# A change to a kernel

A Trainium2 kernel in Tile. Each change is traced through the code before it is run; then its result is given, and at the end why.

## The inputs

From the reference program:

~~~python
D_MODEL = 1024
BATCH = 1
SEQ = 256
DEPTH = 1
GRID_W = 64
CTX_LEN = 256
N_MIXERS = 3
MIX_SHORTCONV = 0
MIX_HYENA = 1
MIX_ATTN = 2
CONV_W = 3
EPS = 1e-6
HY_ORDER = 2
HY_EMB = 33
HY_BANDS = (HY_EMB - 1) // 2
HY_FILTER_HIDDEN = 64
HY_FAST_DECAY = 0.3
HY_SLOW_DECAY = 1.5
HY_TARGET = 1e-2
HEAD_DIM = 128
N_Q_HEADS = D_MODEL // HEAD_DIM
N_KV_HEADS = 2
Q_PER_KV = N_Q_HEADS // N_KV_HEADS
AXIS_DIM = HEAD_DIM // 2
ROPE_THETA = 10000.0
Q_BLOCK = 128
N_EXPERTS = 16
EC_CAPACITY_FACTOR = 2
D_EXPERT = D_MODEL
POOL_WIDTH = D_MODEL // 2
POOL_WINDOWS = (2, 4, 8, 16)
POOL_GROUPS = len(POOL_WINDOWS)
POOL_GROUP_DIM = POOL_WIDTH // POOL_GROUPS
HEAD_DIM_2 = 64
ATTN_WIDTH = D_MODEL - POOL_WIDTH
ATTN_HEADS = ATTN_WIDTH // HEAD_DIM_2
MIX_WIDTH = POOL_WIDTH + ATTN_WIDTH
MOBA_BLOCK = 256
MOBA_TOPK = 3
Q_CHUNK = 128
MEM_LEN = 256
XATTN_HEADS = 4
XATTN_HEAD_DIM = D_MODEL // XATTN_HEADS
D_FF = 2816
CONV_WIDTH = 3
_drawn_inputs = setup_inputs
def setup_inputs(seed=0):
    out = dict(first_inputs(seed))
    for name, value in second_inputs(seed + 1).items():
        if name != "x":
            out[name + "_2"] = value
    return out
def setup_inputs(seed=0):
    import zlib
    import numpy as np
    out = dict(_drawn_inputs(seed))
    spreads = {}
    factors = {'ada_b': 3.322,
     'norm_g': 3.599,
     'q_norm_g_2': 5.714,
     'k_norm_g_2': 5.043,
     'norm_xattn_g_2': 5.977,
     'norm_mem_g_2': 4.188,
     'xq_norm_g_2': 5.873,
     'xk_norm_g_2': 6.696,
     'conv_b_2': 64.0,
     'pool_scale_2': 8.0,
     'norm_ffn_g_2': 8.0}
    for name, (base, spread) in spreads.items():
        noise = np.random.default_rng([zlib.crc32(name.encode()), seed]).standard_normal(out[name].shape)
        drawn = base * np.exp(spread * noise) if base else spread * noise
        out[name] = jnp.asarray(drawn.astype(out[name].dtype))
    for name, factor in factors.items():
        out[name] = (out[name] * factor).astype(out[name].dtype)
    return out
~~~

## The kernel

This version passes the check below. Parts that the changes do not touch are left out, as marked.

~~~python
from contextlib import ExitStack
import concourse.bass as bass
import concourse.tile as tile
from concourse import mybir
from concourse._compat import with_exitstack
from concourse.bass import ds, ts
F32 = mybir.dt.float32
F32R = mybir.dt.float32r
BF16 = mybir.dt.bfloat16
AF = mybir.ActivationFunctionType
ALU = mybir.AluOpType
AX = mybir.AxisListType
PSUM = bass.MemoryType.PSUM
P = 128
S = 256
D = 1024
KT = D // P
NE = 16
CAP = 32
DFF = 2816
NF = DFF // P
EPS = 1e-6
POOL_WINDOWS = (2, 4, 8, 16)
VECS = [
# ... lines 25 to 38 left out
VOFF = {}
# ... lines 40 to 43 left out
NVEC = _n
COFF = {"ident": 0, "iota": 128, "cos": 160, "sin": 288, "inv": 416, "mask": 480}
NCONST = 608
class Pipe:
    def __init__(self, lag):
        self.lag = lag
        self.q = []
        self.due = []
    def add(self, prep, pe, post=None):
        got = prep() if prep else None
        self.q.append([pe, post, got])
        if len(self.q) > 1:
            self._ready(self.q[-2])
        while len(self.q) > self.lag:
            self._pop()
    def _ready(self, e):
        if e[2] is not None and e[2][-1] is not None:
            e[2][-1]()
            e[2] = (*e[2][:-1], None)
    def job(self, fn, *a):
        self.add(None, lambda: fn(*a))
    def later(self, n, fn, *a):
        self.due.append([n, fn, a])
    def _pop(self):
# ... lines 68 to 79 left out
        for d in due:
            if d[0] <= 0:
                d[1](*d[2])
    def flush(self):
        while self.q:
            self._pop()
        while self.due:
            due, self.due = self.due, []
            for d in due:
                d[1](*d[2])
@with_exitstack
def dit_blocks_kernel(
# ... lines 92 to 113 left out
    outT: bass.AP,
    dbg=None,
):
    nc = tc.nc
    mm = nc.tensor.matmul
    ctx.enter_context(tc.manual_schedule())
    cp = ctx.enter_context(tc.tile_pool(name="cp", bufs=1))
    wr = ctx.enter_context(tc.tile_pool(name="wr", bufs=5))
    sp = ctx.enter_context(tc.tile_pool(name="sp", bufs=3))
    pacc = ctx.enter_context(tc.tile_pool(name="pacc", bufs=4, space=PSUM))
    pb = ctx.enter_context(tc.tile_pool(name="pb", bufs=4, space=PSUM))
    sm = ctx.enter_context(tc.tile_pool(name="sm", bufs=2))
    pipe = Pipe(3)
    vec = cp.tile([P, NVEC], F32, name="vec")
    nc.scalar.dma_start(vec, vecs)
    resid = cp.tile([P, KT, S], F32, name="resid")
    nc.sync.dma_start(resid, xT)
    con = cp.tile([P, 480], F32, name="con")
    nc.scalar.dma_start(con, consts[:, 0:480])
    poolw = cp.tile([P, 4, P], F32, name="poolw")
    qkg = cp.tile([P, 4, 64], F32, name="qkg")
    def V(name, i=0, n=1):
        o = VOFF[name] + i
        return vec[:, o : o + n]
    def C(name, n, i=0):
        o = COFF[name] + i
        return con[:, o : o + n]
    gg = cp.tile([P, 2], F32, name="gg")
    nc.gpsimd.tensor_mul(gg, V("xq_norm_g_2", 0, 2), V("xk_norm_g_2", 0, 2))
    ident = C("ident", P)
    ones = cp.tile([P, 1], F32, name="ones")
    nc.gpsimd.memset(ones, 1.0)
    half = cp.tile([P, 16], F32, name="half")
    nc.gpsimd.memset(half, -0.5)
    identb = cp.tile([P, P], BF16, name="identb")
    nc.gpsimd.tensor_copy(identb, ident)
    maskb = cp.tile([P, P], BF16, name="maskb")
    def actA(n):
        return cp.tile([P, 2, KT, S], F32R, tag="actA", name=n)
    def actB(n):
        return cp.tile([P, 2, KT, S], F32R, tag="actB", name=n)
    def f(ap):
        return ap.bitcast(F32)
    uid = [0]
    def nm(s):
        uid[0] += 1
        return f"{s}_{uid[0]}"
    extra = []
    nload = [0]
    def load(src, pieces=1, cols=False):
        nload[0] += 1
        pool = extra[0] if extra and nload[0] % 6 == 0 else wr
        t = pool.tile([P, 4096], F32, tag=f"w_{pool.name}", name=nm("w"))
        t = t.rearrange("p (a b) -> p a b", b=src.shape[2])[:, 0 : src.shape[1]]
        n = src.shape[2 if cols else 1] // pieces
        for i in range(pieces):
            sl = (slice(None), slice(None), ts(i, n)) if cols else (slice(None), ts(i, n))
            nc.sync.dma_start(t[sl], src[sl])
        return t
    def load_cols(w, c0, pieces=1, cols=False):
        return load(w[:, c0 : c0 + 512].rearrange("(k p) n -> p k n", p=P), pieces, cols)
    def load_rows(w, r0, n=512, pieces=1):
        return load(w[r0 : r0 + n, :].rearrange("(k p) n -> p k n", p=P), pieces)
    def split_w(wap):
        a, b = wap.shape[1], wap.shape[2]
        hi = sp.tile([P, a, b], F32R, tag="whi", name=nm("whi"), bufs=4)
        lo = sp.tile([P, a, b], F32R, tag="wlo", name=nm("wlo"))
        nc.scalar.copy(hi, wap)
        return hi, lo, lambda: nc.vector.tensor_sub(lo, wap, f(hi))
    def bank(pool, n="b"):
        return pool.tile([P, 512], F32, tag=pool.name, name=nm(n))
    def products(ps, hi, lo, act, ks, k0, first, last, **kw):
        for part in (ks[:-1], ks[-1:]):
            for k in part:
                mm(ps, hi[:, k], act[:, 0, k0 + k], start=(first and k == ks[0]), stop=False, **kw)
                mm(ps, hi[:, k], act[:, 1, k0 + k], start=False, stop=False, **kw)
            for k in part:
                mm(ps, lo[:, k], act[:, 0, k0 + k], start=False, stop=(last and k == ks[-1]), **kw)
    def proj_chan(w, act, post, pool=None):
        pool = pool or pb
        box = []
        def pe(hi, lo):
            box.append(bank(pool)[:, 0:S])
            products(box[0], hi, lo, act, range(KT), 0, True, True)
        pipe.add(lambda: split_w(w), pe, lambda: post(box[0]))
    def proj_part(w, act, banks, ms, k0, post=None):
        n = w.shape[1]
        out = lambda m: banks[m % 4][:, ts(m // 4, S)]
        def pe(hi, lo):
            for i, m in enumerate(ms):
                products(
                    out(m), hi[:, :, ts(i, P)], lo[:, :, ts(i, P)], act, range(n), k0, k0 == 0 and m < 4, k0 + n == KT, skip_group_check=True
                )
        def fin():
            for m in ms:
                post(m, out(m))
        pipe.add(lambda: split_w(w), pe, fin if post else None)
    def proj_tok(w, act, post, pool=None):
        pool = pool or pb
        pss = []
        def piece(k2):
            def pe(hi, lo):
                if k2 == 0:
                    pss.extend(bank(pool) for _ in range(2))
                for i in range(2):
                    k = 2 * k2 + i
                    for t in range(2):
                        mm(pss[t], act[:, 0, k, ts(t, P)], hi[:, i], start=(k == 0), stop=False)
                        mm(pss[t], act[:, 1, k, ts(t, P)], hi[:, i], start=False, stop=False)
                for i in range(2):
                    k = 2 * k2 + i
                    for t in range(2):
                        mm(pss[t], act[:, 0, k, ts(t, P)], lo[:, i], start=False, stop=(k == KT - 1))
            def fin():
                if k2 == KT // 2 - 1:
                    for t in range(2):
                        post(t, pss[t])
            pipe.add(lambda: split_w(w[:, 2 * k2 : 2 * k2 + 2]), pe, fin)
        return [lambda k2=k2: piece(k2) for k2 in range(KT // 2)]
    def square(src):
        sq = sm.tile([P, S], F32, tag="sq", name=nm("sq"))
        nc.scalar.activation(sq, src, AF.Square)
        return sq
    def add_square(total, src, first):
        if first:
            nc.scalar.activation(total, src, AF.Square)
        else:
            nc.gpsimd.tensor_add(total, total, square(src))
    def sum_sq(ssp, sq, first=True, last=True):
        for t in range(2):
            mm(ssp[:, t : t + 1], sq[:, ts(t, P)], ones, start=(first and t == 0), stop=last, skip_group_check=True)
    def rstd_of(ss, scale, n):
        a = sm.tile([P, n], F32, tag=f"rs_a{n}", name=nm("rsa"))
        nc.vector.tensor_scalar(a, ss, scale, EPS, ALU.mult, ALU.add)
        r = sm.tile([P, n], F32, tag=f"rs_r{n}", name=nm("rsr"))
        nc.gpsimd.tensor_tensor(r, a, half[:, 0:n], ALU.pow)
        return r
    def bcast_cols(ps, r):
        for t in range(2):
            mm(ps[:, ts(t, P)], r[:, t : t + 1].to_broadcast([P, P]), ident, start=True, stop=True)
    def rstd_bcast(r):
        ps = bank(pb)
        bcast_cols(ps[:, 0:S], r)
        rb = sm.tile([P, S], F32, tag="rb", name=nm("rb"))
        nc.vector.tensor_copy(rb, ps[:, 0:S])
        return rb
    def split_act(act, k, src):
        nc.scalar.copy(act[:, 0, k], src)
        nc.vector.tensor_sub(act[:, 1, k], src, f(act[:, 0, k]))
    def split_scaled(act, k, src, col):
        nc.scalar.activation(act[:, 0, k], src, AF.Copy, scale=col)
        def low():
            nc.vector.scalar_tensor_tensor(act[:, 1, k], src, col, f(act[:, 0, k]), ALU.mult, ALU.subtract)
        return low
    mcol = cp.tile([P, 48], F32, name="mcol")
    siluc = cp.tile([P, 8], F32, name="siluc")
    nc.scalar.activation(siluc, V("c", 0, 8), AF.Silu)
    SH1, SC1, G1, SH2, SC2, G2 = (8 * i for i in range(6))
    moe = ctx.enter_context(ExitStack())
    mo = moe.enter_context(tc.tile_pool(name="mo", bufs=1))
    with (
        tc.tile_pool(name="pa", bufs=1) as pa,
        tc.tile_pool(name="pa2", bufs=2) as pa2,
        tc.tile_pool(name="wx", bufs=1) as wx,
    ):
        extra.append(wx)
        def ada_load(g, q, pieces=1):
            return load(ada_w[256 * q : 256 * q + 256, 2048 * g : 2048 * g + 2048].rearrange("(k p) n -> p k n", p=P), pieces)
        ada_ps = {}
        rows = {}
        def ada_piece(g, q, w):
            if q == 0:
                ada_ps[g] = bank(pacc, "ada")
            for i in range(2):
                k = 2 * q + i
# ... lines 289 to 296 left out
            if q == 3:
                rows[g] = pa2.tile([P, 512], F32, tag="rows", name=nm("rows"), bufs=1)
                nc.vector.tensor_copy(rows[g], ada_ps[g])
        def ada_turn(g):
            tp = bank(pacc, "adat")
            for b in range(4):
                nc.tensor.transpose(tp[:, ts(b, P)], rows[g][:, ts(b, P)], ident)
            nc.vector.tensor_add(
                mcol[:, 16 * g : 16 * g + 16].rearrange("p (j b) -> p j b", b=4),
                tp.rearrange("p (b j r) -> p j b r", b=4, j=4)[:, :, :, 0],
                V("ada_b", 16 * g, 16).rearrange("p (j b) -> p j b", b=4),
            )
        w_ada = [ada_load(0, q, 1 + q // 3) for q in range(4)]
        w_c0 = load_cols(sc_w_in, 1024, pieces=4, cols=True)
        mask = pa.tile([P, P], F32, name="mask")
        rtr = pa.tile([P, KT, NE], F32, name="rtr")
        xn = f(actB("xn")[:, 0])
        tot = pa2.tile([P, S], F32, tag="tot", name="tot0")
# ... lines 315 to 319 left out
        ada_piece(0, 1, w_ada[1])
        rb = rstd_bcast(rstd_of(ssp[:, 0:2], 1.0 / D, 2))
        for k in range(KT):
            nc.vector.tensor_mul(xn[:, k], resid[:, k], rb)
        ada_piece(0, 2, w_ada[2])
        ada_piece(0, 3, w_ada[3])
        ada_turn(0)
        gm = pa.tile([P, 8], F32, name="gm1")
        nc.vector.scalar_tensor_tensor(gm, mcol[:, SC1 : SC1 + 8], 1.0, V("norm_g", 0, 8), ALU.add, ALU.mult)
        h = actA("h")
        def norm1():
            tt = {}
            for k in range(KT + 2):
                if k < KT:
                    nc.scalar.activation(h[:, 0, k], xn[:, k], AF.Identity, scale=gm[:, k : k + 1], bias=mcol[:, SH1 + k : SH1 + k + 1])
                    tt[k] = pa2.tile([P, S], F32, tag="ht", name=nm("ht"), bufs=3)
                    nc.gpsimd.tensor_scalar(tt[k], xn[:, k], gm[:, k : k + 1], mcol[:, SH1 + k : SH1 + k + 1], ALU.mult, ALU.add)
                if k >= 2:
                    nc.vector.tensor_sub(h[:, 1, k - 2], tt[k - 2], f(h[:, 0, k - 2]))
# ... lines 339 to 341 left out
        def post_c(m, ps):
            cs[m] = pa2.tile([P, S], F32, tag="c", name=nm("c"), bufs=4)
            nc.scalar.copy(cs[m], ps)
        pads = [pa.tile([P, S + 2], F32, name=f"pad{i}") for i in range(2)]
        for p in pads:
            nc.gpsimd.memset(p[:, 0:1], 0.0)
            nc.gpsimd.memset(p[:, S + 1 : S + 2], 0.0)
        def post_v(m, ps):
            p = pads[m % 2]
            nc.vector.tensor_mul(p[:, 1 : S + 1], cs[m], ps)
            y = pa2.tile([P, S], F32, tag="y", name=nm("y"), bufs=4)
            nc.vector.tensor_scalar_mul(y, p[:, 0:S], V("sc_conv", m))
            for j in range(1, 3):
                nc.vector.scalar_tensor_tensor(y, p[:, j : j + S], V("sc_conv", 8 * j + m), y, ALU.mult, ALU.add)
            ys[m] = y
        def post_b(m, ps):
            if not z:
                z.append(actB("z"))
            zt = pa2.tile([P, S], F32, tag="zt", name=nm("zt"))
            nc.vector.tensor_mul(zt, ys[m], ps)
            split_act(z[0], m, zt)
        gm2 = pa.tile([P, 8], F32, name="gm2")
        rg = pa.tile([P, KT, NE], F32, name="rg")
        lbias = pa.tile([P, NE], F32, name="lbias")
        tot = pa2.tile([P, S], F32, tag="tot", name="tot1")
        psums = {}
        def post_lat(m, ps):
            nc.vector.scalar_tensor_tensor(resid[:, m], ps, mcol[:, G1 + m : G1 + m + 1], resid[:, m], ALU.mult, ALU.add)
            if m < KT - 1:
                add_square(tot, resid[:, m], m == 0)
            else:
                psums["sq"] = square(resid[:, m])
        def lat_logits(m):
            if m == 0:
                psums["lg"] = bank(pacc, "lg")
            for t in range(2):
                mm(
                    psums["lg"][:, ts(t, NE)],
                    resid[:, m, ts(t, P)],
                    rg[:, m],
                    start=(m == 0 and t == 0),
                    stop=(m == KT - 1),
                    skip_group_check=True,
                )
        def router_gain():
            nc.vector.scalar_tensor_tensor(gm2, mcol[:, SC2 : SC2 + 8], 1.0, V("norm_g", 8, 8), ALU.add, ALU.mult)
            nc.vector.tensor_mul(rg, rtr, gm2.rearrange("p (k e) -> p k e", e=1).to_broadcast([P, KT, NE]))
            lb = bank(pacc, "lb")
            for k in range(KT):
                mm(lb[:, 0:NE], mcol[:, SH2 + k : SH2 + k + 1].to_broadcast([P, P]), rtr[:, k], start=(k == 0), stop=(k == KT - 1))
            nc.vector.tensor_copy(lbias, lb[:, 0:NE])
            nc.gpsimd.tensor_copy(maskb, mask)
        def lat_end():
            psums["ss"] = bank(pacc, "ss")
            sum_sq(psums["ss"], tot, True, False)
            sum_sq(psums["ss"], psums["sq"], False, True)
        n = 0
        for hf in range(2):
            for c0, post in ((1024, post_c), (2048, post_v), (0, post_b)):
                w = load_cols(sc_w_in, c0 + 512 * hf) if n else w_c0
                wa = ada_load((n - 1) // 4 + 1, (n - 1) % 4) if n else None
                for i in range(4):
                    m = 4 * hf + i
                    proj_chan(w[:, :, ts(i, P)], h, lambda ps, m=m, post=post: post(m, ps))
                    if n == 0 and i == 0:
                        norm1()
                        nc.scalar.dma_start(mask, consts[:, 480:608])
                        nc.scalar.dma_start(rtr, router.rearrange("(k p) e -> p k e", p=P))
                    if wa is not None and i == 2:
                        pipe.job(ada_piece, (n - 1) // 4 + 1, (n - 1) % 4, wa)
                        if n == 5:
# ... lines 413 to 418 left out
        for m in range(KT):
            proj_chan(w_so[m // 4][:, :, ts(m % 4, P)], z[0], lambda ps, m=m: post_lat(m, ps))
            if m in (0, 2, 4):
                pipe.job(ada_piece, 2, 1 + m // 2, wa[m // 2])
            if m == 5:
                pipe.add(None, lambda: ada_turn(2), router_gain)
            if m == 6:
                for i in range(4):
                    pipe.job(lat_logits, i)
        for i in range(4, KT):
            pipe.job(lat_logits, i)
        pipe.job(lat_end)
        pipe.flush()
        extra.clear()
        if dbg: dbg("lat1", resid)
        rc = rstd_of(psums["ss"][:, 0:2], 1.0 / D, 2)
        logit = pa.tile([P, 2, NE], F32, name="logit")
        for t in range(2):
            nc.vector.scalar_tensor_tensor(logit[:, t], psums["lg"][:, ts(t, NE)], rc[:, t : t + 1], lbias, ALU.mult, ALU.add)
        rbp = bank(pb)
        bcast_cols(rbp[:, 0:S], rc)
        mx = pa.tile([P, 2], F32, name="mx")
        nc.vector.reduce_max(mx, logit, axis=AX.X)
        nmx = pa.tile([P, 2], F32, name="nmx")
        nc.vector.tensor_scalar_mul(nmx, mx, -1.0)
        rb = sm.tile([P, S], F32, tag="rb", name=nm("rb"))
        nc.vector.tensor_copy(rb, rbp[:, 0:S])
        ex = pa.tile([P, 2, NE], F32, name="ex")
        sums = pa.tile([P, 2], F32, name="sums")
        for t in range(2):
            nc.scalar.activation(ex[:, t], logit[:, t], AF.Exp, bias=nmx[:, t : t + 1], accum_out=sums[:, t : t + 1])
        rsum = pa.tile([P, 2], F32, name="rsum")
        nc.vector.reciprocal(rsum, sums)
        aff = mo.tile([P, 2, NE], F32, name="aff")
        for t in range(2):
            nc.vector.tensor_scalar_mul(aff[:, t], ex[:, t], rsum[:, t : t + 1])
        at_ps = bank(pb, "at")
        for t in range(2):
            nc.tensor.transpose(at_ps[0:NE, ts(t, P)], aff[:, t], ident)
        cur = pa2.tile([NE, S], F32, tag="cur", name="cur0")
        nc.vector.tensor_copy(cur, at_ps[0:NE, 0:S])
        h2 = f(actB("h2")[:, 0])
        h2t = f(actA("h2t")[:, 0]).rearrange("p k s -> p (k s)").rearrange("p (t c) -> p t c", t=2)
        for k in range(KT):
            t = pa2.tile([P, S], F32, tag="ht", name=nm("ht"), bufs=3)
            nc.gpsimd.tensor_mul(t, resid[:, k], rb)
            nc.scalar.activation(h2[:, k], t, AF.Identity, scale=gm2[:, k : k + 1], bias=mcol[:, SH2 + k : SH2 + k + 1])
        for q in range(2):
            for t in range(2):
                tp = bank(pb, "tp")
                for i in range(4):
                    nc.tensor.transpose(tp[:, ts(i, P)], h2[:, 4 * q + i, ts(t, P)], ident)
                nc.scalar.copy(h2t[:, t, ts(q, 512)], tp)
        for r in range(CAP // 8):
            m8 = pa.tile([NE, 8], F32, name=f"m8_{r}")
            nc.vector.max(m8, cur)
            nxt = pa2.tile([NE, S], F32, tag="cur", name=f"cur{r + 1}")
            nc.vector.match_replace(nxt, m8, cur, -1.0)
            cur = nxt
        sel = pa.tile([NE, S], F32, name="sel")
        nc.vector.tensor_scalar(sel, cur, 0.0, None, ALU.is_lt)
        cs_ = pa.tile([NE, S], F32, name="cs_")
        nc.vector.tensor_tensor_scan(cs_, sel, sel, 0.0, ALU.add, ALU.bypass)
        nc.vector.tensor_mul(cs_, cs_, sel)
        sl_ps = bank(pacc, "sl")
        for t in range(2):
            nc.tensor.transpose(sl_ps[:, ts(t, NE)], cs_[:, ts(t, P)], ident[0:NE, 0:NE])
        slot = pa.tile([P, 2, NE], F32, name="slot")
        nc.vector.tensor_copy(slot.rearrange("p t e -> p (t e)"), sl_ps[:, 0 : 2 * NE])
        if dbg: dbg("slot", slot); dbg("aff", aff)
        onehot = [mo.tile([P, 2, 4, CAP], F32, name=f"onehot{i}") for i in range(4)]
        for q in range(4):
# ... lines 491 to 497 left out
    mx = moe.enter_context(tc.tile_pool(name="mx", bufs=1))
    xs = [mx.tile([P, KT, 4 * CAP], F32, name=f"xs{i}") for i in range(4)]
    def gather(q):
        for k4 in range(2):
            ps = bank(pb, "gx")
            for i in range(4):
                for t in range(2):
# ... lines 505 to 510 left out
                    )
            (nc.scalar.copy if k4 else nc.vector.tensor_copy)(xs[q][:, 4 * k4 : 4 * k4 + 4].rearrange("p k n -> p (k n)"), ps)
    gather(0)
    kvt = [None]
    sqk = {}
    m_act = []
    def mem_norm():
        w = load(memT)
        ssm = bank(pb, "ssm")
        for k in range(KT):
            sum_sq(ssm, square(w[:, k]), k == 0, k == KT - 1)
        mrb = rstd_bcast(rstd_of(ssm[:, 0:2], 1.0 / D, 2))
        m_act.append(actB("m_act"))
        for k in range(KT):
            nc.vector.scalar_tensor_tensor(w[:, k], w[:, k], V("norm_mem_g_2", k), mrb, ALU.mult, ALU.mult)
            split_act(m_act[0], k, w[:, k])
    def mem_keys(q):
        if q == 0:
            kvt[0] = cp.tile([P, 2, KT, S], F32, tag="actA", name="kvt")
        xkT = kvt[0][:, 0]
        w = load_cols(w_xkv, 512 * q)
        def post_xk(m, ps):
            nc.vector.tensor_scalar_mul(xkT[:, m], ps, gg[:, m % 2 : m % 2 + 1])
            sqk[m] = square(ps)
        def norm(head):
            ssk = bank(pb, "ssk")
            for i in range(2):
                sum_sq(ssk, sqk[2 * head + i], i == 0, i == 1)
            r = rstd_of(ssk[:, 0:2], 1.0 / 256, 2)
            bp = bank(pb, "bk")[:, 0:S]
            bcast_cols(bp, r)
            for i in range(2):
                nc.vector.tensor_mul(xkT[:, 2 * head + i], xkT[:, 2 * head + i], bp)
        for i in range(4):
            m = 4 * q + i
            proj_chan(w[:, :, ts(i, P)], m_act[0], lambda ps, m=m: post_xk(m, ps))
            if i == 3:
                pipe.job(norm, 2 * q)
        pipe.job(norm, 2 * q + 1)
        pipe.flush()
    def mem_values(q):
        xv = kvt[0][:, 1].rearrange("p k s -> p (k s)").rearrange("p (t d) -> p t d", t=2)
        w = load_cols(w_xkv, 1024 + 512 * q)
        for j in proj_tok(w, m_act[0], lambda t, ps: nc.scalar.copy(xv[:, t, ts(q, 512)], ps)):
            j()
        pipe.flush()
    def gathers():
        for q in range(1, 4):
            gather(q)
    beside = {0: gathers, 1: mem_norm}
    for q in range(2):
        beside[2 + q] = lambda q=q: mem_keys(q)
        beside[4 + q] = lambda q=q: mem_values(q)
    nc.scalar.dma_start(poolw, pool_w.rearrange("g c d -> c g d"))
    nc.scalar.dma_start(qkg, qk_g.to_broadcast([P, 4, 64]))
    with tc.tile_pool(name="pe", bufs=2) as pe:
        acc = [bank(pacc, "acc") for _ in range(4)]
        for e in range(NE):
            q4, e4 = e // 4, e % 4
            stp = bank(pb, "stp")
            rep = pe.tile([P, 2, P], F32, tag="rep", name=nm("rep"))
            nc.gpsimd.tensor_copy(
                rep.rearrange("p t (j r) -> p t j r", j=4),
                onehot[q4][:, :, e4].rearrange("p t (j r) -> p t j r", j=1).to_broadcast([P, 2, 4, CAP]),
# ... lines 575 to 589 left out
            for t in range(2):
                nc.tensor.transpose(stp[:, ts(t, P)], rep[:, t], ident)
            for t in range(2):
                mm(stp[:, S : S + 1], rep[:, t], aff[:, t, e : e + 1], start=(t == 0), stop=(t == 1))
            st = pe.tile([P, S], F32R, tag="st", name=nm("st"))
            nc.vector.tensor_copy(st, stp[:, 0:S])
            gcol = pe.tile([P, 1], F32, tag="gcol", name=nm("gcol"))
            nc.vector.tensor_copy(gcol, stp[:, S : S + 1])
            sil = pe.tile([P, 256], F32, tag="sil", name=nm("sil"))
            nc.scalar.activation(sil, gu[:, 0], AF.Silu)
            hid = pe.tile([P, 256], F32, tag="hid", name=nm("hid"))
            nc.vector.tensor_mul(hid, sil, gu[:, 1])
            tp = bank(pb, "hT")
            for a in range(2):
                nc.tensor.transpose(tp[:, ts(a, P)], hid[:, ts(a, P)], ident)
            hT = pe.tile([P, 256], F32, tag="hT", name=nm("hT"))
            nc.vector.tensor_copy(hT, tp[:, 0:256])
            yp = bank(pb, "yp")
            for hf in range(2):
                wt = load_rows(w_downe[e], 512 * hf, pieces=4 if e == NE - 1 and hf else 1)
                for i in range(4):
                    k = 4 * hf + i
# ... lines 612 to 619 left out
            y = [pe.tile([P, 256], F32R, tag=f"y{i}", name=nm("y")) for i in range(2)]
            nc.scalar.activation(y[0], yp[:, 0:256], AF.Copy, scale=gcol)
            nc.vector.scalar_tensor_tensor(y[1], yp[:, 0:256], gcol, f(y[0]), ALU.mult, ALU.subtract)
            for j in range(4):
                for c2 in range(2):
# ... lines 625 to 639 left out
    tp_ = tl.enter_context(tc.tile_pool(name="tp", bufs=1))
    def actC(n):
        return tp_.tile([P, 2, KT, S], F32R, tag="actC", name=n)
    rcb = {}
    totals = {}
    def finish_latent(key, act, gain):
        totals[key] = tp_.tile([P, S], F32, tag="tot", name=f"tot_{key}")
        low = []
        def post(m, ps):
            if key == "mix":
                nc.vector.scalar_tensor_tensor(resid[:, m], ps, mcol[:, G2 + m : G2 + m + 1], resid[:, m], ALU.mult, ALU.add)
            else:
                nc.vector.tensor_add(resid[:, m], ps, resid[:, m])
            low.append(split_scaled(act, m, resid[:, m], V(gain, m)))
            if m:
                low.pop(0)()
            add_square(totals[key], resid[:, m], m == 0)
            if m == KT - 1:
                low.pop(0)()
        return post
    def latent_rstd(key):
        ssp = bank(pb, "ss")
        sum_sq(ssp, totals[key])
        rcb[key] = rstd_of(ssp[:, 0:2], 1.0 / D, 2)
    with tc.tile_pool(name="mi", bufs=1) as px, tc.tile_pool(name="mi2", bufs=2) as px2:
        cosg = px.tile([P, 2, 2, 64], F32, name="cosg")
        sing = px.tile([P, 2, 2, 64], F32, name="sing")
        for t in range(2):
            nc.gpsimd.tensor_mul(cosg[:, t], qkg[:, 0:2], C("cos", 64, 64 * t).rearrange("p (a d) -> p a d", a=1).to_broadcast([P, 2, 64]))
            nc.gpsimd.tensor_mul(sing[:, t], qkg[:, 2:4], C("sin", 64, 64 * t).rearrange("p (a d) -> p a d", a=1).to_broadcast([P, 2, 64]))
        qT = px.tile([P, 4, S], F32, name="qT")
        kT = px.tile([P, 4, S], F32, name="kT")
        vt = px.tile([P, 2, 512], F32, name="vt")
        wk = load_cols(w_in, 1024, pieces=4)
        wq, wv, wu = (load_cols(w_in, c) for c in (512, 1536, 0))
        def hd(ap):
            return ap.rearrange("p (h d) -> p h d", d=64)
        def big(n):
            return px2.tile([P, 512], F32, tag="big", name=nm(n), bufs=5)
        xg = actB("xg")
        post_moe = finish_latent("mix", xg, "norm_mix_g_2")
        def lat2(m):
            post_moe(m, acc[m // 2][:, ts(m % 2, 256)])
        def rstd_mix_b():
            rcb["b"] = rstd_bcast(rcb["mix"])
        turned = {}
        def post_qk(which, t, ps):
# ... lines 687 to 690 left out
            ss = px2.tile([P, 8], F32, tag="ss8", name=nm("ss8"))
            cb = cosg[:, t, which].rearrange("p (h d) -> p h d", h=1)
            sb = sing[:, t, which].rearrange("p (h d) -> p h d", h=1)
            box = []
            def norm():
                nc.vector.reduce_sum(ss, hd(t1), axis=AX.X)
                box.append(rstd_of(ss, 1.0 / 64, 8))
            def rope():
                nc.vector.tensor_mul(hd(raw), hd(raw), box[0].rearrange("p (h d) -> p h d", d=1).to_broadcast([P, 8, 64]))
                t2 = big("t2")
                nc.gpsimd.tensor_mul(hd(t2)[:, :, 0:32], hd(raw)[:, :, 32:64], sb[:, :, 0:32].to_broadcast([P, 8, 32]))
                nc.gpsimd.tensor_mul(hd(t2)[:, :, 32:64], hd(raw)[:, :, 0:32], sb[:, :, 32:64].to_broadcast([P, 8, 32]))
                nc.vector.tensor_mul(hd(t1), hd(raw), cb.to_broadcast([P, 8, 64]))
                box.append(t2)
            def fin():
                nc.vector.tensor_add(t1, t1, box[1])
                turned[which, t] = t1
            pipe.later(1, norm)
            pipe.later(2, rope)
            pipe.later(3, fin)
        def turn_qk(which, t):
            tp = bank(pb, "qkT")
            for i in range(4):
                nc.tensor.transpose(tp[:, ts(i, P)], turned[which, t][:, ts(i, P)], ident)
            nc.scalar.copy((kT if which else qT)[:, :, ts(t, P)], tp.rearrange("p (i n) -> p i n", i=4))
        kj = proj_tok(wk, xg, lambda t, ps: post_qk(1, t, ps))
        qj = proj_tok(wq, xg, lambda t, ps: post_qk(0, t, ps), pool=pacc)
        vj = proj_tok(wv, xg, lambda t, ps: nc.scalar.activation(vt[:, t], ps, AF.Copy, scale=rcb["mix"][:, t : t + 1]), pool=pacc)
        pooled = {}
        def post_u(g, ps):
            win = POOL_WINDOWS[g]
            u = px2.tile([P, 16 + S], F32, tag="u", name=nm("u"), bufs=1)
            nc.gpsimd.memset(u[:, 0:16], 0.0)
            nc.vector.tensor_mul(u[:, 16:], ps, rcb["b"])
            s = u
            step = 1
            while step < win:
                n = px2.tile([P, 16 + S], F32, tag="win", name=nm("win"))
                nc.gpsimd.memset(n[:, 0:16], 0.0)
                nc.gpsimd.tensor_add(n[:, 16:], s[:, 16:], s[:, 16 - step : 16 - step + S])
                s = n
                step *= 2
            pl = px2.tile([P, S], F32, tag="pl", name=nm("pl"))
            nc.gpsimd.tensor_mul(pl[:, 0:16], s[:, 16:32], C("inv", 16, 16 * g))
            nc.gpsimd.tensor_sub(pl[:, 0:16], pl[:, 0:16], u[:, 16:32])
            def fin():
                nc.vector.scalar_tensor_tensor(pl[:, 16:], s[:, 32:], 1.0 / win, u[:, 32:], ALU.mult, ALU.subtract)
                pooled[g] = pl
            pipe.later(1, fin)
        cat = actC("cat")
        def pool_mix(g):
            ps = bank(pb, "pool")[:, 0:S]
            mm(ps, poolw[:, g], pooled[g], start=True, stop=True)
            pipe.later(1, split_scaled(cat, g, ps, V("pool_scale_2", g)))
        st_ = {}
        def scores(hp):
            sps = [bank(pacc, "s") for _ in range(2)]
            for t in range(2):
                for i in range(2):
                    o = sps[i][:, P * t : P * t + P * (t + 1)]
                    mm(o, qT[ts(i, 64), hp, ts(t, P)], kT[ts(i, 64), hp, 0 : P * (t + 1)], start=True, stop=False, skip_group_check=True)
                for i in range(2):
                    mm(sps[i][:, 2 * P * t : 2 * P * t + P], identb, maskb, start=False, stop=True, skip_group_check=True)
            mxs = px2.tile([P, 4], F32, tag="mxs", name=nm("mxs"))
            for i in range(2):
                nc.vector.reduce_max(mxs[:, 2 * i : 2 * i + 1], sps[i][:, 0:P], axis=AX.X)
                nc.vector.reduce_max(mxs[:, 2 * i + 1 : 2 * i + 2], sps[i][:, P : 3 * P], axis=AX.X)
            nc.vector.tensor_scalar_mul(mxs, mxs, -0.125)
            pr = [big("pr") for i in range(2)]
            sums = px2.tile([P, 4], F32, tag="sums", name=nm("sums"))
            for i in range(2):
                for t in range(2):
                    c = slice(2 * i + t, 2 * i + t + 1)
                    sl = slice(P * t, P * t + P * (t + 1))
                    nc.scalar.activation(pr[i][:, sl], sps[i][:, sl], AF.Exp, bias=mxs[:, c], scale=0.125, accum_out=sums[:, c])
            def norm():
                nc.vector.reciprocal(sums, sums)
                dg = px2.tile([P, 4, P], F32, tag="dg", name=nm("dg"), bufs=1)
                for c in range(4):
                    nc.gpsimd.tensor_scalar(dg[:, c], ident, sums[:, c : c + 1], None, ALU.mult)
                st_[hp] = pr, dg
            pipe.later(1, norm)
        def turn_p(hp):
            pr, dg = st_[hp]
            st_[hp] = []
            for i in range(2):
                tp = bank(pb, "pT")
                for b in range(3):
                    mm(tp[:, ts(b, P)], pr[i][:, ts(b, P)], dg[:, 2 * i + (b > 0)], start=True, stop=True)
                pT = big("pT")
                if i:
                    nc.scalar.copy(pT[:, 0 : 3 * P], tp[:, 0 : 3 * P])
                else:
                    nc.vector.tensor_copy(pT[:, 0 : 3 * P], tp[:, 0 : 3 * P])
                st_[hp].append(pT)
        def weigh(hp):
            o_ps = bank(pb, "o")
            for i in range(2):
                h0 = 128 * hp + 64 * i
                mm(o_ps[ts(i, 64), 0:S], vt[:, 0, h0 : h0 + 64], st_[hp][i][:, 0:S], start=True, stop=False, skip_group_check=True)
            for i in range(2):
                h0 = 128 * hp + 64 * i
                mm(o_ps[ts(i, 64), P:S], vt[:, 1, h0 : h0 + 64], st_[hp][i][:, S : S + P], start=False, stop=True, skip_group_check=True)
            split_act(cat, 4 + hp, o_ps[:, 0:S])
        def uj(g):
            proj_chan(wu[:, :, ts(g, P)], xg, lambda ps: post_u(g, ps))
        job = pipe.job
        kj[0]()
# ... lines 799 to 805 left out
        kj[3]()
        if dbg: dbg("lat2", resid)
        qj[0]()
        qj[1]()
        qj[2]()
        job(rstd_mix_b)
        qj[3]()
        job(turn_qk, 1, 0)
        job(turn_qk, 1, 1)
        vj[0]()
        vj[1]()
        vj[2]()
        job(turn_qk, 0, 0)
        job(turn_qk, 0, 1)
        vj[3]()
        job(scores, 0)
        uj(3)
        job(scores, 1)
        uj(2)
        job(turn_p, 0)
        job(scores, 2)
        uj(1)
        job(pool_mix, 3)
        job(weigh, 0)
        job(turn_p, 1)
        job(scores, 3)
        uj(0)
        job(weigh, 1)
        job(turn_p, 2)
        job(pool_mix, 2)
        job(weigh, 2)
        job(pool_mix, 1)
        xg2 = actB("xg2")
        post_wo = finish_latent("x", xg2, "norm_xattn_g_2")
        w_o = [load_cols(w_out, 512 * q) for q in range(2)]
        w_o_ = [w_o[m // 4][:, :, ts(m % 4, P)] for m in range(KT)]
        job(turn_p, 3)
        job(pool_mix, 0)
        job(weigh, 3)
        if dbg: pipe.flush(); dbg("cat", f(cat[:, 0]))
        proj_chan(w_o_[0], cat, lambda ps: post_wo(0, ps))
        proj_chan(w_o_[1], cat, lambda ps: post_wo(1, ps))
        proj_chan(w_o_[2], cat, lambda ps: post_wo(2, ps))
    with tc.tile_pool(name="cx", bufs=1) as px, tc.tile_pool(name="cx2", bufs=2) as px2:
        for m in range(3, KT):
            proj_chan(w_o_[m], cat, lambda ps, m=m: post_wo(m, ps))
        if dbg: pipe.flush(); dbg("lat3", resid)
        rc2 = px.tile([P, 2], F32, name="rc2")
        xqT = px.tile([P, KT, S], F32, name="xqT")
        scq = px.tile([P, 4, 2], F32, name="scq")
        def rstd_x():
            latent_rstd("x")
            nc.vector.tensor_mul(rc2, rcb["x"], rcb["x"])
        def post_xq(m, ps):
            nc.vector.tensor_copy(xqT[:, m], ps)
            if m % 2 == 0:
                sqk[m // 2] = px2.tile([P, S], F32, tag="sqk", name=nm("sqk"))
            add_square(sqk[m // 2], ps, m % 2 == 0)
        def xq_sums(head):
            ssq = bank(pb, "ssq")
            sum_sq(ssq, sqk[head])
            t = px2.tile([P, 2], F32, tag="t2", name=nm("t2"))
            nc.vector.tensor_mul(t, ssq[:, 0:2], rc2)
            r = rstd_of(t, 1.0 / 256, 2)
            pipe.later(1, lambda: nc.vector.scalar_tensor_tensor(scq[:, head], r, 1.0 / 16, rcb["x"], ALU.mult, ALU.mult))
        def xscores(head):
            sps = bank(pb, "xs").rearrange("p (t n) -> p t n", t=2)
            for t in range(2):
                for i in range(2):
                    mm(sps[:, t], xqT[:, 2 * head + i, ts(t, P)], xkT[:, 2 * head + i], start=(i == 0), stop=(i == 1))
            mxs = px2.tile([P, 2], F32, tag="mxs", name=nm("mxs"))
            nc.vector.reduce_max(mxs, sps, axis=AX.X)
            nc.vector.scalar_tensor_tensor(mxs, mxs, -1.0, scq[:, head], ALU.mult, ALU.mult)
            pr = px2.tile([P, 2, S], F32, tag="pr", name=nm("pr"))
            sums = px2.tile([P, 2], F32, tag="sums", name=nm("sums"))
            for t in range(2):
                c = slice(t, t + 1)
                nc.scalar.activation(pr[:, t], sps[:, t], AF.Exp, bias=mxs[:, c], scale=scq[:, head, c], accum_out=sums[:, c])
            def norm():
                nc.vector.reciprocal(sums, sums)
                dg = px2.tile([P, 2, P], F32, tag="dg", name=nm("dg"))
                for t in range(2):
                    nc.gpsimd.tensor_scalar(dg[:, t], ident, sums[:, t : t + 1], None, ALU.mult)
                st_[head] = pr, dg
            pipe.later(1, norm)
        def xturn(head):
            pr, dg = st_[head]
            tp = bank(pb, "xpT")
            for b in range(2):
                for t in range(2):
                    mm(tp[:, b * S + t * P : b * S + t * P + P], pr[:, t, ts(b, P)], dg[:, t], start=True, stop=True)
            pT = px2.tile([P, 2, S], F32, tag="pT", name=nm("pT"))
            nc.scalar.copy(pT.rearrange("p b s -> p (b s)"), tp)
            st_[head] = pT
        def xweigh(head):
            for i in range(2):
                o_ps = bank(pb, "xo")[:, 0:S]
                for b in range(2):
                    mm(o_ps, xv[:, b, 256 * head + P * i : 256 * head + P * i + P], st_[head][:, b], start=(b == 0), stop=(b == 1))
                split_act(oact, 2 * head + i, o_ps)
        oact = actC("oact")
        w_q = [load_cols(w_xq, 512 * q) for q in range(2)]
        def xq(m):
            proj_chan(w_q[m // 4][:, :, ts(m % 4, P)], xg2, lambda ps: post_xq(m, ps))
        xq(0)
        xq(1)
# ... lines 912 to 927 left out
        w_o2 = [load_cols(w_xo, 512 * q) for q in range(2)]
        xo_acc = [bank(pacc, "xoa") for _ in range(4)]
        xg3 = actB("xg3")
        post_xo = finish_latent("f", xg3, "norm_ffn_g_2")
        def xo(m):
            proj_part(w_o2[m // 4][:, 0:4, ts(m % 4, P)], oact, xo_acc, [m], 0)
        def xo4(q, k0):
            proj_part(w_o2[q][:, k0 : k0 + 2], oact, xo_acc, range(4 * q, 4 * q + 4), k0, post_xo if k0 == 6 else None)
        job(xweigh, 1)
        job(xq_sums, 3)
# ... lines 938 to 953 left out
    with tc.tile_pool(name="fp", bufs=2) as fp:
        xo4(1, 6)
        if dbg: pipe.flush(); dbg("lat4", resid)
        acc = None
        cvs = {}
        hds = {}
        def rstd_f_b():
            rcb["fb"] = rstd_bcast(rcb["f"])
        def post_up(fi, a, ps):
            if a == 0:
                cvs[fi] = fp.tile([P, 2, S], F32, tag="cv", name=nm("cv"), bufs=3)
            cv = cvs[fi]
            ch = a * NF + fi
            u = fp.tile([P, S], F32, tag="u", name=nm("u"), bufs=3)
            nc.vector.tensor_mul(u, ps, rcb["fb"])
            nc.scalar.activation(cv[:, a], u, AF.Identity, scale=V("conv_w_2", 88 + ch), bias=V("conv_b_2", ch))
            def taps():
                nc.vector.scalar_tensor_tensor(cv[:, a, 1:S], u[:, 0 : S - 1], V("conv_w_2", 44 + ch), cv[:, a, 1:S], ALU.mult, ALU.add)
                nc.vector.scalar_tensor_tensor(cv[:, a, 2:S], u[:, 0 : S - 2], V("conv_w_2", ch), cv[:, a, 2:S], ALU.mult, ALU.add)
                if a == 0:
                    nc.scalar.activation(cv[:, 0], cv[:, 0], AF.Silu)
                else:
                    nc.vector.tensor_mul(cv[:, 0], cv[:, 0], cv[:, 1])
                    hds[fi] = fp.tile([P, 2, 1, S], F32R, tag="hd", name=nm("hd"), bufs=4)
                    split_act(hds[fi], 0, cv[:, 0])
            pipe.later(1, taps)
        def down_pe(fi, hi, lo):
            h_ = hds[fi]
            for m in range(8):
                o = acc[m // 2][:, ts(m % 2, 256)]
                mm(o, hi[:, m], h_[:, 0, 0], start=(fi == 0 and m % 2 == 0), stop=False, skip_group_check=True)
                mm(o, hi[:, m], h_[:, 1, 0], start=False, stop=False, skip_group_check=True)
                mm(o, lo[:, m], h_[:, 0, 0], start=False, stop=(fi == NF - 1), skip_group_check=True)
        wds = {}
        def down(fi):
            if fi % 4 == 0:
                wds[fi // 4] = load_rows(w_down, P * fi, min(512, DFF - P * fi))
            pipe.add(
                lambda: split_w(wds[fi // 4][:, fi % 4].rearrange("p (m n) -> p m n", m=8)),
                lambda hi, lo: down_pe(fi, hi, lo),
            )
        for fi in range(NF):
            if fi % 2 == 0:
                t = wr.tile([P, 4096], F32, tag="w_wr", name=nm("w"))
# ... lines 998 to 1003 left out
            for a in range(2):
                c0 = a * 256 + (fi % 2) * P
                def post(ps, fi=fi, a=a):
                    if fi:
                        post_up(fi, a, ps)
                    else:
                        pipe.later(3 - 2 * a, post_up, fi, a, ps)
                proj_chan(wt[:, :, c0 : c0 + P], xg3, post)
                if fi == 0:
                    job((latent_rstd, rstd_f_b)[a], *(("f",) if a == 0 else ()))
            if fi == 1:
                acc = [bank(pacc, "facc") for _ in range(4)]
            if fi >= 2:
                down(fi - 2)
        down(NF - 2)
        down(NF - 1)
        pipe.flush()
        for m in range(KT):
            o = fp.tile([P, S], F32, tag="o", name=nm("o"), bufs=8)
            nc.vector.tensor_add(o, acc[m // 2][:, ts(m % 2, 256)], resid[:, m])
            (nc.sync if m % 2 else nc.scalar).dma_start(outT[ts(m, P), :], o)
def _constants():
    import numpy as np
    con = np.zeros((P, NCONST), np.float32)
    con[:, 0:128] = np.eye(P, dtype=np.float32)
    q, k = np.arange(P)[:, None], np.arange(P)[None, :]
    con[:, 480:608] = np.where(k <= q, 0.0, -1e30)
    con[:, 128:160] = np.arange(1, CAP + 1, dtype=np.float32)
# ... lines 1032 to 1070 left out
def kernel(**inputs):
# ... lines 1072 to 1076 left out
    args = [
        nc.dram_tensor(f"in_{n}", v.shape, mybir.dt.from_np(v.dtype), kind="ExternalInput").ap() for n, v in arrays.items()
    ]
    out = nc.dram_tensor("outT", (D, S), F32, kind="ExternalOutput").ap()
# ... lines 1081 to 1085 left out
~~~

## The check

Each version is built for the chip and then run in the instruction-level simulator with its race detector on. The run must end, and the outputs must be finite and agree with the reference within bounds. A version can fail by a data race, a semaphore race, a deadlock, NaN or inf, wrong values, a read of memory that it has not written, or a refusal by the build. The simulator fills memory that was never written with NaN and refuses most reads of bytes that still belong to an earlier tile. Tile gives a tile its slot at its first write; tiles of one tag take their slots in the order in which the code first writes them, while other ready work may be reordered; a deadlock over slots is found when the kernel is built.

## Change 1, to the kernel above

~~~diff
--- before.py
+++ after.py
@@ -763,13 +763,14 @@
                     c = slice(2 * i + t, 2 * i + t + 1)
                     sl = slice(P * t, P * t + P * (t + 1))
                     nc.scalar.activation(pr[i][:, sl], sps[i][:, sl], AF.Exp, bias=mxs[:, c], scale=0.125, accum_out=sums[:, c])
-            def norm():
-                nc.vector.reciprocal(sums, sums)
-                dg = px2.tile([P, 4, P], F32, tag="dg", name=nm("dg"), bufs=1)
-                for c in range(4):
-                    nc.gpsimd.tensor_scalar(dg[:, c], ident, sums[:, c : c + 1], None, ALU.mult)
-                st_[hp] = pr, dg
-            pipe.later(1, norm)
+            st_[hp] = pr, sums
+        def diag(hp):
+            pr, sums = st_[hp]
+            nc.vector.reciprocal(sums, sums)
+            dg = px2.tile([P, 4, P], F32, tag="dg", name=nm("dg"), bufs=1)
+            for c in range(4):
+                nc.vector.tensor_scalar_mul(dg[:, c], ident, sums[:, c : c + 1])
+            st_[hp] = pr, dg
         def turn_p(hp):
             pr, dg = st_[hp]
             st_[hp] = []
@@ -822,33 +823,46 @@
         uj(3)
         job(scores, 1)
         uj(2)
+        job(diag, 0)
+        uj(1)
         job(turn_p, 0)
+        job(diag, 1)
         job(scores, 2)
-        uj(1)
+        job(weigh, 0)
+        uj(0)
+        job(turn_p, 1)
         job(pool_mix, 3)
-        job(weigh, 0)
-        job(turn_p, 1)
+        job(diag, 2)
         job(scores, 3)
-        uj(0)
+        job(pool_mix, 2)
         job(weigh, 1)
-        job(turn_p, 2)
-        job(pool_mix, 2)
-        job(weigh, 2)
-        job(pool_mix, 1)
         xg2 = actB("xg2")
         post_wo = finish_latent("x", xg2, "norm_xattn_g_2")
         w_o = [load_cols(w_out, 512 * q) for q in range(2)]
-        w_o_ = [w_o[m // 4][:, :, ts(m % 4, P)] for m in range(KT)]
+        wo_acc = [bank(pacc, "woa") for _ in range(4)]
+        def wo(m, k0):
+            proj_part(w_o[m // 4][:, k0 : k0 + 4, ts(m % 4, P)], cat, wo_acc, [m], k0, post_wo if k0 else None)
+        job(pool_mix, 1)
+        job(turn_p, 2)
+        job(diag, 3)
+        job(pool_mix, 0)
+        job(weigh, 2)
+        wo(0, 0)
+        wo(1, 0)
         job(turn_p, 3)
-        job(pool_mix, 0)
+        wo(2, 0)
+        wo(3, 0)
         job(weigh, 3)
-        if dbg: pipe.flush(); dbg("cat", f(cat[:, 0]))
-        proj_chan(w_o_[0], cat, lambda ps: post_wo(0, ps))
-        proj_chan(w_o_[1], cat, lambda ps: post_wo(1, ps))
-        proj_chan(w_o_[2], cat, lambda ps: post_wo(2, ps))
+        wo(4, 0)
+        wo(5, 0)
+        wo(6, 0)
+        wo(7, 0)
+        wo(0, 4)
+        wo(1, 4)
+        wo(2, 4)
     with tc.tile_pool(name="cx", bufs=1) as px, tc.tile_pool(name="cx2", bufs=2) as px2:
         for m in range(3, KT):
-            proj_chan(w_o_[m], cat, lambda ps, m=m: post_wo(m, ps))
+            wo(m, 4)
         if dbg: pipe.flush(); dbg("lat3", resid)
         rc2 = px.tile([P, 2], F32, name="rc2")
         xqT = px.tile([P, KT, S], F32, name="xqT")
@@ -885,7 +899,7 @@
                 nc.vector.reciprocal(sums, sums)
                 dg = px2.tile([P, 2, P], F32, tag="dg", name=nm("dg"))
                 for t in range(2):
-                    nc.gpsimd.tensor_scalar(dg[:, t], ident, sums[:, t : t + 1], None, ALU.mult)
+                    nc.vector.tensor_scalar_mul(dg[:, t], ident, sums[:, t : t + 1])
                 st_[head] = pr, dg
             pipe.later(1, norm)
         def xturn(head):
~~~

### Trace

1. The diff by hunk.
 - `scores`: `pipe.later(1, norm)` goes; `st_[hp] = pr, sums`. New `diag(hp)` does the reciprocal, writes `dg` (`bufs=1`) with four `nc.vector.tensor_scalar_mul` in place of `nc.gpsimd.tensor_scalar`.
 - Job list: `diag` jobs inserted; `uj(1)`, `uj(0)`, `weigh`, `turn_p`, `pool_mix` moved. It touches tags `u` (1), `win` (2), `pl` (2), `big` (5), `sums` (2), `pb` (4 banks).
 - `w_out`: `proj_chan` into `pb` becomes `wo(m, k0)` through `proj_part`, in four `pacc` banks `wo_acc`.
 - `cx`: `wo(m, 4)` for m = 3..7; the cross-attention `dg` moves to Vector.

2. Is the `diag` operand form legal? `ident` is SBUF [128,128], `sums[:, c:c+1]` is [P,1] F32, the output is SBUF. Vector accepts a per-partition pointer scalar, as the Trainium skill states in its Vector operand page. The reciprocal precedes the four multiplies in code, and Tile supplies the wait for the read after write. Legal.

3. Does each `st_[hp]` hold the expected pair? `scores(0)` stores `(pr, sums)`, `diag(0)` replaces it by `(pr, dg)`, `turn_p(0)` unpacks that. Orders: scores 1, diag 1, turn_p 1; scores 2, diag 2, turn_p 2; scores 3, diag 3, turn_p 3. `dg` has one slot: diag 1 follows turn_p 0, diag 2 follows turn_p 1, diag 3 follows turn_p 2. `sums` has two slots: scores 2 reuses that of scores 0, last read by diag 0. These close.

4. `big`, five slots. Scores 0 and 1 hold four, `turn_p(0)` takes the fifth for its first `pT` and one released by `pr[0]` for its second. Scores 2 then needs two: one comes from `pr[1]` of head pair 0, the other only from `weigh(0)`, the next PE job. That job needs the `pT` copies already issued. Scores 3 similarly waits for `weigh(1)`, with only `pool_mix(2)` between. No cycle from this tag alone.

5. `wo` accumulation. For k0 = 0, n = 4: `start` is `k0 == 0 and m < 4`, so m = 0..3 start banks 0..3. m = 4..7 use columns 256..511 of those banks without start, after those starts. The Trainium skill's PSUM page says a start clears the bank's bits over the written quadrants, so unset columns are overwritten; m = 4..7 are therefore correct. For k0 = 4, `last` is 4 + 4 == 8, true, and `post_wo` runs. `hi[:, k]` indexes 0..3 while `act` indexes 4..7. Values close.

6. Are `cat` slices written before `wo` reads? Slices 0..3 come from `pool_mix` 3, 2, 1, 0; the last low half is `later(1)`, with `weigh(2)` between it and `wo(0, 0)`. Slices 4..7 end at `weigh(3)`, and `wo(4..7, 0)` stand before `wo(0, 4)`. `wo_acc` first writes follow all scores, whose `pacc` banks are released by the max and exp reads. Closed.

7. `pl` has two slots, from `px2` with `bufs=2`. `post_u` writes run for groups 3, 2, 1, 0. pl(3) takes slot 0, pl(2) slot 1, and pl(1) needs slot 0 back, released by `mm(ps, poolw[:, g], pooled[g], ...)` in `pool_mix(3)`. Before the change, `pool_mix(3)` is the job right after `uj(1)`. Now the PE order is uj 1, turn_p 0, (diag 1), scores 2, weigh 0, uj 0, turn_p 1, pool_mix 3. Who stalls meanwhile? GpSimd stalls at `pl[:, 0:16]`. Vector also writes this tile: `fin` does `scalar_tensor_tensor(pl[:, 16:], ...)`, emitted by `pipe.later(1, fin)`.

8. What follows `fin(1)` on Vector, and does a PE job ahead of `pool_mix(3)` need it? `_pop` is partly left out; the visible end runs due items as pops proceed, so `fin(1)` falls around the pop of turn_p 0, or diag 1 at one pop later. The lag is 3. Adding `uj(0)` pops diag 1; adding `turn_p(1)` then calls `_ready` on `uj(0)`, which emits `nc.vector.tensor_sub(lo, wap, f(hi))`. In either case that subtraction is behind `fin(1)` on Vector. `uj(0)`'s matmuls read `lo`, and `uj(0)` is ahead of `pool_mix(3)` on PE. With the first timing `diag(1)`'s multiplies are behind `fin(1)` too, and `turn_p(1)` reads that `dg`.

9. The cycle in emitted order: Vector `fin(1)` waits for slot 0 of `pl`; slot 0 waits for `pool_mix(3)` on PE; PE is held at `uj(0)` for `lo`, behind `fin(1)` on Vector. Would reordering break it? By data alone, `lo` and `diag(1)` do not need pl(1), so a scheduler free to pass them over `fin(1)` would escape. The kernel enters `tc.manual_schedule()`, whose name points to the written order per engine; the printed lines do not define it further. Read so, it also keeps `pool_mix(3)` behind `uj(0)` on PE.

10. Did the old order hold the same cycle for pl(0)? It waits for `pool_mix(2)`, with weigh 1 and turn_p 2 between. `turn_p(2)` used the dg of `norm(2)`, emitted well before `fin(0)`, and no projection stood between. It had no cycle; the new spacing creates one. The `u` tag (one slot) adds to it: u(0) waits for `fin(1)`, holding the bank of `uj(0)`.

11. The `cx` `dg` change: two multiplies on Vector with an SBUF [P,1] scalar, two slots, after the reciprocal. Harmless. The smaller `whi` and `wlo` shapes share tags with larger ones, so no growth.

12. Weighed: arithmetic, PSUM bits and first writes hold. The outstanding fault is the third `pl` tile, whose slot is freed only behind work queued after its own Vector writer. The forecast is a deadlock over slots, found at the build, with the remaining doubt on how freely the scheduler reorders Vector work.

Verdict before the run: it deadlocks (chance of passing: 32 in 100).

### Result

The version deadlocked.

~~~text
DeadlockException: Deadlock detected!
Tile w_846_6003 (needed by I-6004, InstDMACopy from kernel.py::171) is waiting for a slot of tag 'w_wr' of pool 'wr' (bufs=5); all of that tag's slots are held by w_587_4624, w_719_5273, w_720_5275, w_782_5625, w_783_5627.
Tile pl_694_5158 (needed by I-5159, InstTensorTensor from kernel.py::734) is waiting for a slot of tag 'pl' of pool 'mi2' (bufs=2); all of that tag's slots are held by pl_674_5046, pl_688_5114.
If the tiles on a line above must be live at the same time, raise bufs= for their tag or give some of them another tag.
  line 1095, in kernel: with tile.TileContext(nc) as tc:
~~~

## Trying a fix

Steps 7 and 9 found this: `pl_694`, third of its tag, is group 1's, waiting at line 734 for the slot that `pool_mix(3)` frees. `w_846` waiting for a `w_wr` slot is likely collateral. The repair must queue `pool_mix(3)` before `uj(0)`.

~~~diff
--- before.py
+++ after.py
@@ -826,4 +826,5 @@
         job(diag, 0)
         uj(1)
+        job(pool_mix, 3)
         job(turn_p, 0)
         job(diag, 1)
@@ -832,5 +833,4 @@
         uj(0)
         job(turn_p, 1)
-        job(pool_mix, 3)
         job(diag, 2)
         job(scores, 3)
~~~

With `pool_mix(3)` right after `uj(1)`, no PE work between them needs Vector work behind `fin(1)`. Group 0's `pl` waits for `pool_mix(2)`; before that stand `turn_p(1)` and `scores(3)`, whose inputs are emitted ahead of `fin(0)`. No tile or space is added. The new order of `pb` banks, and a second cycle in `big` or `wo_acc` hidden by the first, are the remaining risks; the recount finds neither closed. Chance of passing: 83 in 100.

The patched version passed the check.

The pass confirms the order, with the `w_wr` wait gone too; the patched version was not run on a chip. It cures the fault. The cause's "must queue" is too strong: the message also offers to raise `bufs=`. The forecast's "emitted ahead of `fin(0)`" rests on the partly left-out `_pop`. Given up is the change's later place for `pool_mix(3)`.

## Why change 1 failed

The deciding rule comes from message and code: a slot returns only after its tile's last access, here a read, and that reader stood behind TensorE work whose operand was queued on Vector behind `fin(1)`, a later write of the tile that waited for the slot. Before the change, `pool_mix(3)` came directly after `uj(1)`, with no projection between the blocked tile and its release.

On a chip. The build stops while the instructions are being ordered, so no program exists and nothing reaches a chip.

The trace in hindsight. The forecast of the trace was right, and steps 7 to 9 decided it. The pop count of step 8 recounts: with lag 3, adding `uj(0)` pops `diag(1)`, and adding `turn_p(1)` readies `uj(0)`. Step 9 starts the circle at `fin(1)`; the first writer of the tile in the code, and the instruction that the message names, is the GpSimd multiply of step 7.

The exact place of `fin(1)` rested on the partly left-out `_pop`; either timing named gives the circle. The reading of `tc.manual_schedule()` in step 9 was a guess from its name, and the deadlock shows that the Vector work did not escape past `fin(1)`. Step 10 is wrong that the `u` tag adds to the circle: it closes before `uj(0)` can finish, and `u(0)` comes only after that. The wait of `u(0)` for `fin(1)` also stands in the patched version, where it does no harm.

To carry over. When jobs are reordered, count for each tag with few slots the tiles first written before the job that frees the oldest tile, and check whether that freeing job waits, through any engine, for work queued behind a write of the blocked tile.
